# A change to a kernel

A Trainium2 kernel in raw Bass. Each change is traced through the code before it is run; then its result is given, and at the end why.

## The inputs

From the reference program:

~~~python
D_MODEL = 2048
BATCH = 1
SEQ = 256
DEPTH = 1
DEC_BATCH = 8
DEC_SEQ = 16
PAST_LEN = 256
CHUNK = 64
SWA_WIDTH = D_MODEL // 2
GLA_WIDTH = D_MODEL - SWA_WIDTH
SWA_HEAD_DIM = 64
SWA_HEADS = SWA_WIDTH // SWA_HEAD_DIM
SWA_KV_HEADS = max(1, SWA_HEADS // 8)
SWA_GROUP = SWA_HEADS // SWA_KV_HEADS
WINDOW = 128
WINDOW_CHUNKS = WINDOW // CHUNK
BAND = (WINDOW_CHUNKS + 1) * CHUNK
GLA_HEADS = 4
GLA_DV = GLA_WIDTH // GLA_HEADS
GLA_DK = GLA_DV // 2
GLA_GATE_RANK = 16
GLA_GATE_NORM = 16.0
GLA_BLOCK = 16
N_GROUPS = 4
EXPERTS_PER_GROUP = 8
N_EXPERTS = N_GROUPS * EXPERTS_PER_GROUP
TOP_K = 2
EXPERT_HIDDEN = D_MODEL // 4
MOE_BLOCK = 128
N_MOD = 6
EPS = 1e-6
NEG_INF = -1e30
IN_SIZES = (SWA_HEADS * SWA_HEAD_DIM, SWA_KV_HEADS * SWA_HEAD_DIM, SWA_KV_HEADS * SWA_HEAD_DIM,
            GLA_HEADS * GLA_DK, GLA_HEADS * GLA_DK, GLA_HEADS * GLA_DV, GLA_HEADS * GLA_DV,
            GLA_GATE_RANK)
D_IN = sum(IN_SIZES)
~~~

The reference program's inputs, by name, type and shape:

~~~text
x_prompt: float32 [1, 256, 2048]
x_sample: float32 [8, 16, 2048]
cache_swa_k: float32 [1, 8, 128, 2, 64]
cache_swa_v: float32 [1, 8, 128, 2, 64]
state_gla: float32 [1, 8, 4, 128, 256]
c_prompt: float32 [1, 2048]
c_sample: float32 [8, 2048]
g_mix_norm: float32 [1, 2048]
g_ffn_norm: float32 [1, 2048]
w_ada: float32 [1, 2048, 12288]
b_ada: float32 [1, 12288]
w_in: float32 [1, 2048, 4368]
attn_sinks: float32 [1, 16]
w_gla_gate: float32 [1, 16, 512]
b_gla_gate: float32 [1, 512]
g_gla_norm: float32 [1, 256]
w_out: float32 [1, 2048, 2048]
w_router_group: float32 [1, 2048, 4]
b_router_group: float32 [1, 4]
w_router_expert: float32 [1, 2048, 32]
b_router_expert: float32 [1, 32]
w_expert_gate: float32 [1, 32, 2048, 512]
w_expert_up: float32 [1, 32, 2048, 512]
w_expert_down: float32 [1, 32, 512, 2048]
g_final: float32 [2048]
~~~

## The kernel

This version passes the check below. Parts that the changes do not touch are left out, as marked.

~~~python
from contextlib import ExitStack
import concourse.bass as bass
from concourse import mybir
from concourse.alu_op_type import AluOpType as ALU
ACT = mybir.ActivationFunctionType
AX = mybir.AxisListType
F32 = mybir.dt.float32
I32 = mybir.dt.int32
U32 = mybir.dt.uint32
P = 128
D = 2048
KC = D // P
NT = 3
TOK = NT * P
NMOD = 6
# ... lines 16 to 19 left out
NE, GRP, EPG = 32, 4, 8
# ... lines 21 to 23 left out
QN = 512
# ... lines 25 to 28 left out
PRE = 8
RING = 12
# ... lines 31 to 33 left out
U_OUT = U_V + 16
U_MOE = U_OUT + 16
UE = 12
def wait_count(eng, sem, n):
    if not isinstance(n, int) or n > 0:
        eng.wait_ge(sem, n)
def peeled(eng, body, times, chain=None, per=0):
# ... lines 41 to 52 stand in the diff
    def __call__(self, ins):
        ins.then_inc(self.sem, 1)
        self.n += 1
        self.eng.wait_ge(self.sem, self.extra + self.n)
# ... lines 57 to 59 left out
    def wait(self):
        self.eng.wait_ge(self.sem, self.extra + self.n)
    def loop_from_one(self, per):
        self.n -= per
    def enter(self, i, per):
        self.at, self.per, self.extra = self.n, per, i * per
    def leave(self, times):
        assert self.n - self.at == self.per, (self.n - self.at, self.per)
        self.n, self.extra = self.at + times * self.per, 0
def encoder_step(nc, A, O):
    with ExitStack() as ctx:
        def sb(name, shape, dt=F32):
            return ctx.enter_context(nc.sbuf_tensor(name, shape, dt))
        def sem(name):
            return ctx.enter_context(nc.semaphore(name))
        ring = sb("ring", [P, RING * D])
        xbuf = sb("xbuf", [P, NT * D])
        hbuf = sb("hbuf", [P, KC * TOK])
        zbuf = sb("zbuf", [P, 16 * TOK])
        dbuf = sb("dbuf", [P, 2 * D])
        kva = sb("kva", [P, NT, 256])
        modr = sb("modr", [P, NMOD, QN])
# ... lines 82 to 87 left out
        ident = sb("ident", [P, P])
        tri_lt = sb("tri_lt", [P, P])
        ones = sb("ones", [P, P])
# ... lines 91 to 94 left out
        token = sb("token", [P, NT, 1])
        pair = sb("pair", [P, NT, 2])
        half = sb("half", [P, 1])
        half_off = sb("half_off", [P, 1])
        stat = sb("stat", [P, 64])
        rs = sb("rs", [P, 3, 4])
# ... lines 101 to 106 stand in the diff
        ov_f = hbuf[0:1, 4096:5120]
        ov_i = sb("ov_i", [1, 64], I32)
        cur = sb("cur", [P, 8, 1], I32)
        gcur, scur, ocur_i = cur[:, 0:2, :], cur[:, 2:4, :], cur[:, 4, :]
        ocur = stat[:, 56:60].unsqueeze(2)
        bank = [ctx.enter_context(nc.psum_tensor(f"bank{i}", [P, QN], F32)) for i in range(8)]
        h2_dram = nc.dram_tensor("h2_rows", (2 * TOK, D // 2), F32, kind="Internal").ap()
        y_dram = nc.dram_tensor("y_rows", (4 * TOK, D // 2), F32, kind="Internal").ap()
        mod_dram = nc.dram_tensor("mod_rows", (4, 9, D), F32, kind="Internal").ap()
        slots_dram = nc.dram_tensor("slot_table", (NE * TOK + P, 1), I32, kind="Internal").ap()
# ... lines 117 to 135 left out
        after = arena[:, 6272:6400]
# ... lines 137 to 148 left out
        PT = dbuf[:, 3072:4096].rearrange("p (u n) -> p u n", u=2)
# ... lines 150 to 169 left out
        kflat = kva[:, :, :].rearrange("p t c -> p (t c)")
        wr = kflat[:, 0:576].rearrange("p (k c) -> p k c", k=KC)
        br = kflat[:, 576:612]
        gbc = dbuf[:, :].rearrange("p (q c) -> p q c", q=2)
# ... lines 174 to 180 left out
        mods_free = modr[:, 0:3, :].rearrange("p m c -> p (m c)")
        rank_hot = mods_free[:, 0:384].rearrange("p (t q s) -> p t q s", t=NT, q=2)
        pick_val = mods_free[:, 512:896].rearrange("p (t q a e) -> p t q a e", t=NT, q=2, a=2)
        x1_parts = stat[:, 8:20].rearrange("p (t b) -> p t b", t=NT)
        xg = [zbuf[:, 1024 * u:1024 * u + 1024] for u in range(2)]
        xeT = [zbuf[:, 2048 + 1024 * u:3072 + 1024 * u].rearrange("p (c q s) -> p c q s", c=8, q=2)
               for u in range(2)]
        ysb = [zbuf[:, 4096 + 1024 * u:5120 + 1024 * u] for u in range(2)]
        sg = [hbuf[:, 256 * u:256 * u + 256] for u in range(2)]
        hid = [hbuf[:, 512 + 256 * u:768 + 256 * u] for u in range(2)]
# ... lines 191 to 199 stand in the diff
        pick_sb, mod_t = sem("pick_sb"), sem("mod_t")
        brow_in, brow_ps, bcol_sb, part_sb, ab_sb = (sem(n) for n in ("brow_in", "brow_ps", "bcol_sb", "part_sb", "ab_sb"))
        ident_ready, gate_zero, consts = sem("ident_ready"), sem("gate_zero"), sem("consts")
# ... lines 203 to 211 left out
        lg_ps, lg_ln, lg_sb = sem("lg_ps"), sem("lg_ln"), sem("lg_sb")
        cum_ps, cum_exp, qk_sb, a_ps, a_sb = sem("cum_ps"), sem("cum_exp"), sem("qk_sb"), sem("a_ps"), sem("a_sb")
        suf_ps, suf_exp, kk_sb, go_ps, gla_consts = sem("suf_ps"), sem("suf_exp"), sem("kk_sb"), sem("go_ps"), sem("gla_consts")
# ... lines 215 to 238 stand in the diff
        ch_v, ch_a, ch_p, ch_r = sem("ch_v"), sem("ch_a"), sem("ch_p"), sem("ch_r")
        w_ada, w_in, w_out = A["w_ada"][0], A["w_in"][0], A["w_out"][0]
        ada_v = w_ada.rearrange("(k p) (m c) -> p k m c", p=P, m=NMOD)
        in_v = w_in.rearrange("(k p) c -> p k c", p=P)
        out_v = w_out.rearrange("(k p) c -> p k c", p=P)
        eg_v = A["w_expert_gate"][0].rearrange("e (g p c) f -> p e g (c f)", g=2, c=8)
# ... lines 245 to 248 left out
        yout = [O["y_prompt"][0, 0:P, :], O["y_prompt"][0, P:2 * P, :],
                O["y_sample"].rearrange("b t d -> (b t) d")]
        y_rows = y_dram.rearrange("(k t p g) c -> t p k (g c)", k=2, t=NT, g=2)
        h2_rows = h2_dram.rearrange("(t p g) c -> t p (g c)", t=NT, g=2)
        ORDER = (2, 0, 1)
# ... lines 254 to 259 stand in the diff
        def slot_step(hf):
            for s in range(26):
                if 2 + 38 * s // 26 == hf:
# ... lines 263 to 272 left out
        block = ctx.enter_context(nc.Block())
        @block.sync
        def _(sp):
            sp.dma_start(crow[0:1, :], A["c_prompt"]).then_inc(c_in, 16)
            sp.dma_start(crow[1:9, :], A["c_sample"]).then_inc(c_in, 16)
            for t in range(2):
                sp.dma_start(x[:, t, :], A["x_prompt"][0, t * P:(t + 1) * P, :]).then_inc(x_in[t], 16)
            sp.dma_start(x[:, 2, :], A["x_sample"].rearrange("b t d -> (b t) d")).then_inc(x_in[2], 16)
            sp.dma_start(brow[0:32, :], A["b_ada"][0, 0:2 * D].rearrange("(k c) -> k c", c=P)).then_inc(brow_in, 16)
            sp.dma_start(brow[32:48, :], A["g_mix_norm"][0].rearrange("(k c) -> k c", c=P)).then_inc(brow_in, 16)
# ... lines 283 to 315 left out
            for i in range(28):
                n = U_T + i
                c = (QN, COL_QB, COL_QB + QN, COL_VB + 2 * QN, COL_VB + 3 * QN, COL_VB, COL_VB + QN)[i // 4]
                fetch_w(n, in_v[:, 4 * (i % 4):4 * (i % 4) + 4, c:c + QN], quad(w_slot(n)))
                for a in range(ada_by(i), ada_by(i + 1)):
                    fetch_row(a)
            for i in range(16):
                n, c = U_OUT + i, QN * (i // 4)
# ... lines 324 to 334 stand in the diff
                    if first:
                        if j < 4:
                            last = max(n for n in range(U_MOE) if w_slot(n) in (j, j + 1))
                            sp.wait_ge(unit_used, last + 1)
                        elif j == PRE:
                            sp.wait_ge(h2_v, 12)
                            sp.wait_ge(h2_out[1], 16)
                        else:
                            sp.wait_ge(h2T_ps, 8)
                            sp.wait_ge(h2_out[0], 16)
                    else:
                        sp.wait_ge(unit_used, U_MOE + UE * (e - 1) + j + 2)
                    half_v = (eg_v, eu_v, ed_v)[j // 4][:, bass.ds(e, 1), j % 4 // 2, :]
                    sp.dma_start(unit_pair(j), half_v.rearrange("p e f -> p (e f)")).then_inc(loaded[j], 16)
            for j in (4, 6):
                sp.wait_ge(kv_ps, 12)
                sp.wait_ge(sp_out, 16)
                sp.wait_ge(s_st[1], 64)
                sp.dma_start(unit_pair(j), eu_v[:, 0, j // 2 - 2, :]).then_inc(loaded[j], 16)
# ... lines 354 to 370 stand in the diff
            g = nc.gpsimd
            link(g.memset(ident[:, :], 0.0))
            link(g.affine_select(out=ident[:, :], in_=ident[:, :], compare_op=ALU.not_equal, fill=1.0, base=0,
                                 pattern=[[-1, P]], channel_multiplier=1))
            link(g.memset(stat[:, :], 0.0))
            g.memset(stat[:, 45:46], EPS).then_inc(ident_ready, 1)
# ... lines 377 to 474 left out
            g.affine_select(out=after, in_=after, compare_op=ALU.is_gt, fill=0.0, base=0,
                            pattern=[[-1, P]], channel_multiplier=1).then_inc(gla_consts, 1)
            pool.wait_ge(mods, 5)
            for q in range(4):
                g.dma_start(mod_dram[:, :, QN * q:QN * q + QN].rearrange("m r c -> r m c"),
                            modr[32 * q:32 * q + 9, 2:6, :]).then_inc(mod_out, 16)
# ... lines 481 to 486 left out
            g.dma_start(wr[:, :, 0:GRP], A["w_router_group"][0].rearrange("(k p) c -> p k c", p=P)).then_inc(router_in, 16)
            g.dma_start(wr[:, :, GRP:], A["w_router_expert"][0].rearrange("(k p) c -> p k c", p=P)).then_inc(router_in, 16)
            g.dma_start(br[:, 0:GRP], A["b_router_group"].broadcast_to([P, GRP])).then_inc(router_in, 16)
            g.dma_start(br[:, GRP:], A["b_router_expert"].broadcast_to([P, NE])).then_inc(router_in, 16)
            def spread_rows(prompt, sample, m, signal):
                row = mod_dram[m]
                if len(prompt.shape) == 3:
                    row = row.rearrange("r (b c) -> r b c", b=4)
                g.dma_start(prompt, row[0:1].broadcast_to([P] + list(prompt.shape[1:]))).then_inc(signal, 16)
# ... lines 496 to 501 stand in the diff
            g.dma_start(O["gla_state_prompt"][0, 0].rearrange("h k v -> k h v"),
                        state.rearrange("p (h v) -> p h v", h=GH)).then_inc(sp_out, 16)
            for u in range(2):
                pool.wait_ge(s_new, 4 * u + 8)
# ... lines 506 to 509 left out
            pool.wait_ge(s_new, 12)
            spread_rows(*gain_rows, 2, norm_in)
            spread_rows(*shift_rows, 1, norm_in)
            for i, t in enumerate(ORDER):
                pool.wait_ge(h2_v, 4 * i + 4)
                g.dma_start(h2_rows[t], h2[t]).then_inc(h2_out[t], 16)
            pool.wait_ge(unit_used, U_MOE)
# ... lines 517 to 525 left out
            def gather(idx, u):
                settle(0)
                g.indirect_dma_start(xg[u], None, h2_dram, bass.IndirectOffsetOnAxis(idx.bitcast(U32), 0),
                                     bounds_check=rows_max, oob_is_err=False).then_inc(gat[u], 16)
            def scatter(idx, u):
                settle(1)
                g.indirect_dma_start(y_dram, bass.IndirectOffsetOnAxis(idx.bitcast(U32), 0), ysb[u], None,
                                     bounds_check=pairs_max, oob_is_err=False).then_inc(sct[u], 16)
            def column(out, tab, c):
                link(g.tensor_copy(out, tab[:, bass.ds(c, 1)]))
# ... lines 536 to 552 stand in the diff
                    pool.wait_ge(y_v, 2 * i + (u + 1))
                    pool.wait_ge(y_a, 2 * i + (u + 1))
                    column(scur[:, u, :], stab, 2 * i + u)
# ... lines 556 to 591 stand in the diff
        def _(pe):
            mm, tr = nc.tensor.matmul, nc.tensor.transpose
# ... lines 594 to 600 left out
            tr(bank[6][:, 128:176], brow, ident[0:48, 0:48]).then_inc(brow_ps, 1)
# ... lines 602 to 609 left out
            def landed_w(n):
                pe.wait_ge(loaded[w_slot(n)], landing["w", n])
                return unit(w_slot(n))
            def landed_a(n):
                pe.wait_ge(loaded[a_slot(n)], landing["a", n])
# ... lines 615 to 1043 left out
            pe.wait_ge(x1, 5)
# ... lines 1045 to 1057 left out
            pe.wait_ge(x1, 6)
# ... lines 1059 to 1061 left out
            pe.wait_ge(hot_sb, 1)
            table(2)
            pe.wait_ge(hot_sb, 2)
            table(0)
# ... lines 1066 to 1072 stand in the diff
                for c in range(8):
                    last = tr(bank[c // 4][:, (c % 4) * P:(c % 4 + 1) * P], rows[:, c, :], ident[:, :])
                last.then_inc(eT_ps, 1)
            def expert_landed(j, e):
                j -= j % 2
                pe.wait_ge(loaded[j], 16 * loads[j] + 16 + e * 16)
            def up(u, e, t_need):
                pe.wait_ge(eT_v, t_need)
                pe.wait_ge(eT_a, t_need)
                for j in range(8):
                    expert_landed(j, e)
                    w = unit(j).rearrange("p (k f) -> p k f", k=4)
                    for kk_ in range(4):
                        k = 4 * (j % 4) + kk_
                        for q in range(2):
                            last = mm(bank[2 + u][64 * q:64 * q + 64, 256 * (j // 4):256 * (j // 4) + 256],
                                      xeT[u][:, k % 8, k // 8, :], w[:, kk_, 256 * q:256 * q + 256],
                                      start=(k == 0), stop=(k == KC - 1))
                    last.then_inc(unit_used, 1)
            def hidden_T(u, e):
                pe.wait_ge(hid_sb, e + 1)
                units = hid[u].rearrange("p (n c) -> p c n", c=2)
# ... lines 1095 to 1106 stand in the diff
                        for q in range(2):
                            last = mm(bank[5 + n][64 * q:64 * q + 64, :], hidT[u][:, k % 2, k // 2, :],
# ... lines 1109 to 1121 stand in the diff
            n_over = pe.value_load(ov_i[0:1, 0:1], min_val=0, max_val=NOVER)
# ... lines 1123 to 1134 stand in the diff
            af = nc.scalar.activation
            cp = nc.scalar.copy
            def inv_rms(sq, n_done, cols, out, n, root=rs):
                act.wait_ge(sq, n_done)
                af(root[:, 0, out], stat[:, cols], ACT.Ln, scale=1.0 / n, bias=stat[:, 45:46]).then_inc(rlog, 1)
                rcount[0] += 1
                act.wait_ge(rlog, rcount[0])
                af(root[:, 0, out], root[:, 0, out], ACT.Exp, scale=-0.5).then_inc(rstd, 1)
# ... lines 1143 to 1145 left out
            af(ctmp.rearrange("p k r -> p (k r)"), bank[5][:, 0:9 * KC], ACT.Exp, scale=-1.0).then_inc(c_exp, 1)
            for t in range(NT):
                act.wait_ge(x_in[t], 16)
# ... lines 1149 to 1152 left out
                af(hbuf[:, 0:D], x[:, t, :], ACT.Square, accum_out=stat[:, t:t + 1]).then_inc(xsq, 1)
# ... lines 1154 to 1189 left out
            def probs_copy(r):
# ... lines 1191 to 1193 left out
                src, dst = bank[6], PT[:, r % 2, :]
# ... lines 1195 to 1202 left out
            def values_copy(r):
                act.wait_ge(o_ps, r + 1)
                src = bank[4][:, 384:512]
# ... lines 1206 to 1261 left out
            def head_norms(t, p):
                n = 3 * p + t
                act.wait_ge(go_ps, n + 1)
                for hh in range(2):
                    last = af(ogsq[:, hh * DV:(hh + 1) * DV], bank[O_BANK[t]][:, hh * DV:(hh + 1) * DV], ACT.Square,
                              accum_out=hsum[:, 2 * n + hh:2 * n + hh + 1])
# ... lines 1268 to 1334 left out
            for n, G in enumerate(GROUPS):
                act.wait_ge(g_arg, n + 1)
                af(rt[:, G, 128:134], rt[:, G, 128:134], ACT.Exp).then_inc(g_exp, 1)
            def rows_copy(u, n):
                act.wait_ge(eT_ps, n + 1)
                cp(xeT[u][:, 4:8, :, :].rearrange("p c q s -> p (c q s)"), bank[1][:, :]).then_inc(eT_a, 1)
            def exp_gate(u, e):
                act.wait_ge(gu_ps_need(e)[0], gu_ps_need(e)[1])
                af(sg[u], bank[2 + u][:, 0:256], ACT.Exp, scale=-1.0).then_inc(gu_exp, 1)
# ... lines 1344 to 1392 stand in the diff
            v = nc.vector
            ts, tt, stt, cp = v.tensor_scalar, v.tensor_tensor, v.scalar_tensor_tensor, v.tensor_copy
# ... lines 1395 to 1423 left out
            for g in range(4):
                for m in range(2):
# ... lines 1426 to 1428 left out
                    src = bank[6][:, 36 * m:36 * m + 36].rearrange("p (c r) -> p c r", r=9)
# ... lines 1430 to 1656 left out
            gated_norm(1, 1)
            gated_norm(2, 1)
# ... lines 1659 to 1665 stand in the diff
                return tt(xs, xs, mul_tmp[:, t, :], ALU.add)
            for b in range(3):
                dve.wait_ge(unit_used, U_OUT + 4 * b + 4)
                if b:
                    dve.wait_ge(x1, b)
                for t in range(NT):
                    last = residual(t, b)
                last.then_inc(x1, 1)
            def normed_rows(i):
                t = ORDER[i]
                if i < 2:
                    dve.wait_ge(out_ps, i + 1)
                else:
                    dve.wait_ge(unit_used, U_MOE)
                dve.wait_ge(x1, 3 + i)
                residual(t, 3).then_inc(x1, 1)
                dve.wait_ge(x1sq, 10 + i)
                v.tensor_reduce(stat[:, t:t + 1], x1_parts[:, t, :], AX.X, ALU.add).then_inc(x1sum, 1)
# ... lines 1684 to 1759 left out
            cp(stat[:, 44:45], stat[:, 0:1]).then_inc(tabs, 1)
            link(stt(rt[:, :, 142:144], rt[:, :, 88:90], float(TOK), rt[:, :, 140:142], ALU.mult, ALU.add))
            link(cp(dest_i[:, :].rearrange("p (q t) -> p t q", q=2), rt[:, :, 142:144]))
            cp(stat[:, 43:44], stat[:, 0:1]).then_inc(dest_rdy, 1)
            def rows_copy(u, n):
                dve.wait_ge(eT_ps, n + 1)
                cp(xeT[u][:, 0:4, :, :].rearrange("p c q s -> p (c q s)"), bank[0][:, :]).then_inc(eT_v, 1)
            def hidden(u, e):
                dve.wait_ge(gu_exp, e + 1)
# ... lines 1769 to 1771 left out
                tt(hid[u], sg[u], bank[2 + u][:, 256:512], ALU.mult).then_inc(hid_sb, 1)
            def y_copy(u, e, sct_need):
                dve.wait_ge(unit_used, U_MOE + UE + e * UE)
                wait_count(dve, sct[u], sct_need)
                cp(ysb[u][:, 0:QN], bank[5][:, :]).then_inc(y_v, 1)
            rows_copy(0, 0)
            dve.wait_ge(g_exp, 2)
            group_sum, pair_sum, second = rt[:, :, 136], rt[:, :, 137], rt[:, :, 132]
            link(v.tensor_reduce(group_sum, rt[:, :, 128:132], AX.X, ALU.add))
            link(ts(pair_sum, second, 1.0, None, ALU.add))
# ... lines 1782 to 1788 stand in the diff
            for w in range(1, TOK // W):
                link(stt(ex, cnt, float(w * W), ex, ALU.is_gt, ALU.add))
# ... lines 1791 to 1803 left out
            link(v.tensor_reduce(res[:, 1 + NOVER:1 + 2 * NOVER], le, AX.X, ALU.add))
            o = res[:, 1 + NOVER:1 + 2 * NOVER]
            link(tt(o, iota_e[0:1, 0:NOVER], o, ALU.subtract))
            link(ts(o, o, 1.0, float(W), ALU.add, ALU.mult))
            link(stt(o, res[:, 1:1 + NOVER], float(TOK), o, ALU.mult, ALU.add))
# ... lines 1809 to 1859 stand in the diff
        "w_expert_down", "g_final"]
_OUTS = [("y_prompt", (1, 256, 2048)), ("y_sample", (8, 16, 2048)), ("swa_k_prompt", (1, 1, 128, 2, 64)),
# ... lines 1862 to 1880 left out
~~~

## The check

Each version is built for the chip and then run in the instruction-level simulator with its race detector on. The run must end, and the outputs must be finite and agree with the reference within bounds. A version can fail by a data race, a semaphore race, a deadlock, NaN or inf, wrong values, a read of memory that it has not written, or a refusal by the build. The simulator fills memory that was never written with NaN and refuses most reads of bytes that still belong to an earlier tile. The race detector takes semaphore waits and drains, with what follows from them, as order. Queue order serves between TensorE's matmuls and transposes, except in the row-tile case below; on another engine it does not order a compute instruction's write after an earlier compute instruction's read, whatever the distance. It also counts as data races, when nothing orders them, two engines on one PSUM bank and 32-partition quadrant, reads included; two matmuls from different row tiles of one tiling mode into one bank and quadrant; and two Pool instructions in which different Q7 cores both read or both write the same 16 partitions, the cores being counted from each operand's start partition. A wait on an engine's compute instruction covers its earlier compute instructions. Most reads of SBUF or PSUM bytes last written under another tensor's name are refused, padding included.

## Change 1, to the kernel above

~~~diff
--- before.py
+++ after.py
@@ -41,12 +41,13 @@
     body(0)
     if chain:
         chain.loop_from_one(per)
-    with eng.Fori(1, times) as i:
+    with eng.Fori(1, times - 1) as i:
         if chain:
             chain.enter(i, per)
         body(i)
         if chain:
-            chain.leave(times)
+            chain.leave(times - 1)
+    body(times - 1)
 class Chain:
     def __init__(self, eng, sem):
         self.eng, self.sem, self.n, self.extra, self.at = eng, sem, 0, 0, 0
@@ -101,6 +102,7 @@
         rt = low[:, 0:NT * 256].rearrange("p (t c) -> p t c", t=NT)
         gtab = sb("gtab", [P, NE + 1])
         stab = sb("stab", [P, NE])
+        slot_pair = sb("slot_pair", [P, 1])
         dest_i = sb("dest_i", [P, 2 * NT], I32)
         tok_i = sb("tok_i", [P, 2 * NT], I32)
         gate = sb("gate", [P, 2, NT])
@@ -191,9 +193,18 @@
         hidT = [hbuf[:, 1024 + 256 * u:1280 + 256 * u].rearrange("p (c q s) -> p c q s", c=2, q=2)
                 for u in range(2)]
         gfin = hbuf[:, 2048:4096]
+        gate_half = hbuf[:, 5120:6144]
+        iota_p = mods_free[:, 0:2 * TOK]
+        hot = mods_free[:, 2 * TOK + 128:3 * TOK + 128]
+        mods_late = modr[:, 3:6, :].rearrange("p m c -> p (m c)")
+        diag = mods_late[:, 0:768].rearrange("p (q t n) -> p q t n", q=2, t=NT)
+        gate_row = mods_late[:, 768:1536]
+        zero = modr[:, 5, :]
+        hot2 = kflat
+        y_prompt = zbuf[:, 4096:5120]
         yk = [ring[:, 4096 * t:4096 * t + 4096].rearrange("p (k d) -> p k d", k=2) for t in range(NT)]
         sqf = ring[:, 12288:14336]
-        loaded = [sem(f"loaded{s}") for s in range(RING)]
+        loaded = [sem(f"loaded{s}") if s < PRE or s % 2 == 0 else None for s in range(RING)]
         unit_used, ada_used = sem("unit_used"), sem("ada_used")
         x_in = [sem("x_in0"), sem("x_in1"), sem("x_in_s")]
         c_in, small_in, cache_in, bias_in = (sem(n) for n in ("c_in", "small_in", "cache_in", "bias_in"))
@@ -215,24 +226,26 @@
         silu_sb, qs_sb, past_ps, past_sb = sem("silu_sb"), sem("qs_sb"), sem("past_ps"), sem("past_sb")
         s_in = [sem("s_in0"), sem("s_in1")]
         s_st = [sem("s_st0"), sem("s_st1")]
-        kv_ps, s_new, inter, sp_out = sem("kv_ps"), sem("s_new"), sem("inter"), sem("sp_out")
+        kv_ps, s_new, sp_out = sem("kv_ps"), sem("s_new"), sem("sp_out")
         osq, r_exp, og_sb, ogT_ps, ogT_sb = sem("osq"), sem("r_exp"), sem("og_sb"), sem("ogT_ps"), sem("ogT_sb")
         mod_out, gate_in, norm_in, gbc_in, ffn_in = (sem(n) for n in ("mod_out", "gate_in", "norm_in", "gbc_in", "ffn_in"))
-        x_in2, x1, x1sq, x1sum = sem("x_in2"), sem("x1"), sem("x1sq"), sem("x1sum")
-        out_ps, h2_v, hot_sb, table_ps, count_ps = sem("out_ps"), sem("h2_v"), sem("hot_sb"), sem("table_ps"), sem("count_ps")
+        x1, x1sq, x1sum = sem("x1"), sem("x1sq"), sem("x1sum")
+        out_ps, h2_v, hot_sb, table_ps = sem("out_ps"), sem("h2_v"), sem("hot_sb"), sem("table_ps")
         h2_out = [sem("h2_out0"), sem("h2_out1"), sem("h2_out2")]
         h2T_ps, h2T_sb, logit_ps = sem("h2T_ps"), sem("h2T_sb"), sem("logit_ps")
         g_arg, g_exp, rank_rdy, rank_ps, dest_rdy = sem("g_arg"), sem("g_exp"), sem("rank_rdy"), sem("rank_ps"), sem("dest_rdy")
         slots_init, slots_set, tabs = sem("slots_init"), sem("slots_set"), sem("tabs")
-        ov_rdy, xg_zero, gfin_in = sem("ov_rdy"), sem("xg_zero"), sem("gfin_in")
+        ov_rdy, gfin_in = sem("ov_rdy"), sem("gfin_in")
         gat = [sem("gat0"), sem("gat1")]
         sct = [sem("sct0"), sem("sct1")]
         eT_ps, eT_v, eT_a = sem("eT_ps"), sem("eT_v"), sem("eT_a")
-        gu_ps, gu_exp, hid_sb, hT_ps, hT_sb = sem("gu_ps"), sem("gu_exp"), sem("hid_sb"), sem("hT_ps"), sem("hT_sb")
-        y_v, y_a, moe_done, y_gated = sem("y_v"), sem("y_a"), sem("moe_done"), sem("y_gated")
+        gu_exp, hid_sb, hT_ps, hT_sb = sem("gu_exp"), sem("hid_sb"), sem("hT_ps"), sem("hT_sb")
+        y_v, y_a, y_gated = sem("y_v"), sem("y_a"), sem("y_gated")
+        y_zero, gates_sb, diag_sb, rows_ps, hot_rdy, iota_rdy = (sem(n) for n in ("y_zero", "gates_sb", "diag_sb", "rows_ps", "hot_rdy", "iota_rdy"))
+        early, block_rdy, last_rdy, y2_rdy = sem("early"), sem("block_rdy"), sem("last_rdy"), sem("y2_rdy")
+        over_ps, over_x, late_ps = sem("over_ps"), sem("over_x"), sem("late_ps")
         yk_in = [sem("yk_in0"), sem("yk_in1"), sem("yk_in2")]
-        fin_rs, fin_mul = sem("fin_rs"), sem("fin_mul")
-        fin_sum, fin_sq, fin_rdy, fin_out = sem("fin_sum"), sem("fin_sq"), sem("fin_rdy"), sem("fin_out")
+        fin_sum, fin_rdy, fin_out = sem("fin_sum"), sem("fin_rdy"), sem("fin_out")
         rlog, rstd = sem("rlog"), sem("rstd")
         ocur_rdy = sem("ocur_rdy")
         ocur_in, router_in = sem("ocur_in"), sem("router_in")
@@ -254,6 +267,7 @@
         TR_BANKS = (6, 7, 0, 1)
         GROUPS = (slice(2, 3), slice(0, 2))
         LOGITS = {2: (2, 0), 0: (5, 0), 1: (5, 64)}
+        LATE_BANKS = ((0, 1, 2, 3), (4, 7, 5, 6), (0, 1, 2, 3))
         RANKS = {2: (3, 0), 0: (4, 0), 1: (4, 32)}
         O_BANK, ST_BANK, M_BANK = (3, 4, 7), (5, 6), (5, 6, 5)
         STEPS = [(t, 4 * half + m) for half in range(2) for t in range(2) for m in range(4)]
@@ -324,11 +338,11 @@
                 if i == 4:
                     sp.wait_ge(ogT_ps, 6)
                     sp.wait_ge(og_sb, 6)
-                    sp.dma_start(x[:, 0, :], A["x_prompt"][0, 0:P, :]).then_inc(x_in2, 16)
-                    sp.dma_start(x[:, 2, :], A["x_sample"].rearrange("b t d -> (b t) d")).then_inc(x_in2, 16)
+                    sp.dma_start(x[:, 0, :], A["x_prompt"][0, 0:P, :]).then_inc(x_in[0], 16)
+                    sp.dma_start(x[:, 2, :], A["x_sample"].rearrange("b t d -> (b t) d")).then_inc(x_in[2], 16)
                 if i == 8:
                     sp.wait_ge(kv_ps, 12)
-                    sp.dma_start(x[:, 1, :], A["x_prompt"][0, P:2 * P, :]).then_inc(x_in2, 16)
+                    sp.dma_start(x[:, 1, :], A["x_prompt"][0, P:2 * P, :]).then_inc(x_in[1], 16)
                 fetch_w(n, out_v[:, 4 * (i % 4):4 * (i % 4) + 4, c:c + QN], quad(w_slot(n)))
             def expert(e, first):
                 for j in (0, 2, 8, 10) if first else range(0, UE, 2):
@@ -354,17 +368,37 @@
             expert(0, True)
             with sp.Fori(1, NE) as e:
                 expert(e, False)
+            def rows_back(t):
+                sp.dma_start(yk[t], y_rows[t]).then_inc(yk_in[t], 16)
+            for t in range(NT):
+                sp.wait_ge(unit_used, U_MOE + UE * (NE - 1) + 2 * t + 2)
+                if t == 0:
+                    sp.wait_ge(sct[0], 16 * 16)
+                    sp.wait_ge(sct[1], 16 * 15)
+                rows_back(t)
             sp.wait_ge(ov_rdy, 1)
             n_over = sp.value_load(ov_i[0:1, 0:1], min_val=0, max_val=NOVER)
+            sp.wait_ge(yk_in[2], 16)
             with sp.If(n_over > 0):
+                sp.wait_ge(early, 2)
                 with sp.Fori(0, n_over) as i:
                     e = sp.value_load(ov_i[0:1, bass.ds(i + 1, 1)], min_val=0, max_val=NE - 1)
                     for j in range(0, UE, 2):
                         sp.wait_ge(unit_used, U_MOE + UE * (NE - 1) + UE * i + j + 2)
                         half_v = (eg_v, eu_v, ed_v)[j // 4][:, bass.ds(e, 1), j % 4 // 2, :]
                         sp.dma_start(unit_pair(j), half_v.rearrange("p e f -> p (e f)")).then_inc(loaded[j], 16)
+                sp.wait_ge(last_rdy, 1)
+                rows_back(2)
+                sp.wait_ge(yk_in[2], 32)
             with sp.Else():
                 sp.nop()
+            sp.nop().then_inc(y2_rdy, 1)
+            for t in range(NT):
+                for hh in range(2):
+                    c = slice(1024 * hh, 1024 * hh + 1024)
+                    sp.wait_ge(fin_rdy, 2 * t + hh + 1)
+                    sp.dma_start(yout[t][:, c], x[:, t, c]).then_inc(fin_out, 16)
+            sp.wait_ge(fin_out, 32 * NT)
         @block.gpsimd
         def _(pool):
             link = Chain(pool, ch_p)
@@ -496,6 +530,9 @@
                 for b in range(DEC_B):
                     g.dma_start(sample[DEC_T * b:DEC_T * b + DEC_T], row[b + 1:b + 2].broadcast_to([DEC_T] + list(sample.shape[1:]))).then_inc(signal, 16)
             pool.wait_ge(mod_out, 64)
+            link(g.memset(zero, 0.0))
+            g.dma_start(y_dram.rearrange("(p n) (b c) -> p (n b) c", p=P, c=QN),
+                        zero.unsqueeze(1).broadcast_to([P, 8 * NT, QN])).then_inc(y_zero, 16)
             pool.wait_ge(unit_used, U_OUT)
             spread_rows(gsb[:, :, 0, :], gsb[:, :, 1, :], 0, gate_in)
             pool.wait_ge(s_new, 4)
@@ -536,17 +573,20 @@
             column(gcur[:, 0, :], gtab, 0)
             gather(gcur[:, 0, :], 0)
             pool.wait_ge(logit_ps, NT)
+            g.iota(iota_p, [[1, 2 * TOK]], base=0, channel_multiplier=0,
+                   allow_small_or_imprecise_dtypes=True).then_inc(iota_rdy, 1)
             spread_rows(gbc[:, 0, :], gbc[:, 1, :], 3, gbc_in)
+            for q in range(2):
+                g.dma_start(gate_half[64 * q:64 * q + 64, :],
+                            mod_dram[3, 0:1, 1024 * q:1024 * q + 1024].broadcast_to([64, 1024])).then_inc(gbc_in, 16)
             pool.wait_ge(x1, 6)
             g.dma_start(gfin, A["g_final"].unsqueeze(0).broadcast_to([P, D])).then_inc(gfin_in, 16)
-            pool.wait_ge(slots_init, 16)
-            pool.wait_ge(dest_rdy, 1)
-            for c in range(2 * NT):
-                g.indirect_dma_start(slots_dram, bass.IndirectOffsetOnAxis(dest_i[:, c:c + 1].bitcast(U32), 0),
-                                     tok_i[:, c:c + 1], None).then_inc(slots_set, 16)
+            pool.wait_ge(y_zero, 16)
             pool.wait_ge(tabs, 2)
             def expert_rows(i):
                 for u in range(2):
+                    if isinstance(i, int) and 2 * i + u == NE - 1:
+                        return
                     wait_count(pool, eT_ps, 2 * i + u)
                     column(gcur[:, 1 - u, :], gtab, 2 * i + (u + 1))
                     gather(gcur[:, 1 - u, :], 1 - u)
@@ -556,36 +596,30 @@
                     scatter(scur[:, u, :], u)
             peeled(pool, expert_rows, NE // 2, link, 8)
             link.wait()
-            pool.wait_ge(gat[0], 16 * 17)
+            pool.wait_ge(gat[1], 16 * 16)
+            pool.wait_ge(sct[0], 16 * 16)
+            pool.wait_ge(sct[1], 16 * 15)
+            pool.wait_ge(slots_init, 16)
+            pool.wait_ge(dest_rdy, 1)
             pool.wait_ge(ov_rdy, 1)
-            pool.wait_ge(sct[0], 16 * 16)
-            pool.wait_ge(sct[1], 16 * 16)
-            pool.wait_ge(slots_set, 16 * 2 * NT)
             n_over = pool.value_load(ov_i[0:1, 0:1], min_val=0, max_val=NOVER)
             with pool.If(n_over > 0):
+                for c in range(2 * NT):
+                    g.indirect_dma_start(slots_dram, bass.IndirectOffsetOnAxis(dest_i[:, c:c + 1].bitcast(U32), 0),
+                                         tok_i[:, c:c + 1], None).then_inc(slots_set, 16)
+                pool.wait_ge(slots_set, 16 * 2 * NT)
                 with pool.Fori(0, n_over) as i:
-                    link.enter(i, 2)
+                    link.enter(i, 1)
                     at = pool.value_load(ov_i[0:1, bass.ds(i + 1 + NOVER, 1)], min_val=0, max_val=NE * TOK)
+                    pool.wait_ge(block_rdy, i + 1)
                     for q in range(2):
                         g.dma_start(cur[64 * q:64 * q + 64, 4, :], slots_dram[bass.ds(at, W), :]).then_inc(ocur_in, 16)
                     pool.wait_ge(ocur_rdy, i + 1)
                     gather(gcur[:, 0, :], 0)
-                    pool.wait_ge(y_v, NE + 1 + i)
-                    pool.wait_ge(y_a, NE + 1 + i)
-                    scatter(scur[:, 0, :], 0)
                     link.wait()
-                    pool.wait_ge(sct[0], 16 * 17 + 16 * i)
-                    pool.wait_ge(gat[0], 16 * 18 + 16 * i)
+                    pool.wait_ge(gat[0], 16 * 17 + 16 * i)
             with pool.Else():
                 pool.nop()
-            pool.nop().then_inc(moe_done, 1)
-            for t in range(NT):
-                pool.wait_ge(fin_rdy, t + 1)
-                if t < 2:
-                    g.tensor_tensor(x[:, t, :], x[:, t, :], gfin, ALU.mult).then_inc(fin_mul, 1)
-                    pool.wait_ge(fin_mul, t + 1)
-                g.dma_start(yout[t], x[:, t, :]).then_inc(fin_out, 16)
-            pool.wait_ge(fin_out, 16 * NT)
             pool.wait_ge(sp_out, 16)
             pool.wait_ge(kv_out, 64)
         @block.tensor
@@ -1066,7 +1100,7 @@
             table(1).then_inc(table_ps, 1)
             for j in range(NT):
                 last = mm(bank[6][:, 0:NE], ones[:, :], rt[:, ORDER[j], 96:128], start=(j == 0), stop=(j == NT - 1))
-            last.then_inc(count_ps, 1)
+            last.then_inc(table_ps, 1)
             def rows_T(u, e, gat_need):
                 pe.wait_ge(gat[u], gat_need)
                 rows = xg[u].rearrange("p (n c) -> p c n", c=8)
@@ -1095,12 +1129,12 @@
                 for c in range(2):
                     last = tr(bank[4][:, c * P:(c + 1) * P], units[:, c, :], ident[:, :])
                 last.then_inc(hT_ps, 1)
-            def down(u, e):
+            def down(u, e, copied=None):
                 pe.wait_ge(hT_sb, e + 1)
                 if isinstance(e, int) and e == 0:
                     pe.wait_ge(ov_rdy, 1)
-                wait_count(pe, y_v, e)
-                wait_count(pe, y_a, e)
+                wait_count(pe, y_v, e if copied is None else copied)
+                wait_count(pe, y_a, e if copied is None else copied)
                 for k in range(4):
                     expert_landed(8 + k, e)
                     for n in range(2):
@@ -1109,13 +1143,32 @@
                                       unit(8 + k)[:, 1024 * q + QN * n:1024 * q + QN * n + QN],
                                       start=(k == 0), stop=(k == 3))
                     last.then_inc(unit_used, 1)
+            def gate_rows():
+                pe.wait_ge(diag_sb, 1)
+                for q, b in ((0, 3), (1, 7)):
+                    for t in range(NT):
+                        last = mm(bank[b][:, 128 + t * P:256 + t * P], ones[:, :], diag[:, q, t, :], start=True, stop=True)
+                    last.then_inc(rows_ps, 1)
+            def back_to_tokens(t, n, b, more):
+                r = slice(64 * (n // 2), 64 * (n // 2) + 64)
+                src = ysb[1] if t == 2 else y_prompt
+                if more:
+                    for k in range(2):
+                        mm(bank[b][:, :], diag[:, k, t, :], yk[t][:, k, QN * n:QN * n + QN], start=(k == 0), stop=False)
+                return mm(bank[b][:, :], hot[r, t * P:t * P + P], src[r, QN * (n % 2):QN * (n % 2) + QN],
+                          start=not more, stop=True)
             rows_T(0, 0, 16)
             def two_experts(i):
                 for u in range(2):
                     e = 2 * i + u
+                    if isinstance(i, int) and e == 1:
+                        pe.wait_ge(gates_sb, 1)
                     up(u, e, e + 1)
-                    rows_T(1 - u, e + 1, 16 * i + 16 * (1 + u))
+                    if not (isinstance(i, int) and e == NE - 1):
+                        rows_T(1 - u, e + 1, 16 * i + 16 * (1 + u))
                     hidden_T(u, e)
+                    if isinstance(i, int) and e == 0:
+                        gate_rows()
                     down(u, e)
             peeled(pe, two_experts, NE // 2)
             pe.wait_ge(ov_rdy, 1)
@@ -1123,12 +1176,26 @@
             with pe.If(n_over > 0):
                 with pe.Fori(0, n_over) as i:
                     e = i + NE
-                    rows_T(0, e + 1, 16 * 18 + 16 * i)
-                    up(0, e, e + 2)
+                    pe.wait_ge(block_rdy, i + 1)
+                    pe.wait_ge(hot_rdy, i + 1)
+                    for t in range(NT):
+                        for n in range(4):
+                            wait_count(pe, over_x, 12 * i + 4 * t + n)
+                            back_to_tokens(t, n, 7, False).then_inc(over_ps, 1)
+                    rows_T(0, e, 16 * 17 + 16 * i)
+                    up(0, e, e + 1)
                     hidden_T(0, e)
-                    down(0, e)
+                    down(0, e, 2 * i + NE + 1)
             with pe.Else():
                 pe.nop()
+            pe.wait_ge(last_rdy, 1)
+            for t in range(NT):
+                if t == 2:
+                    pe.wait_ge(y2_rdy, 1)
+                for n in range(4):
+                    if t == 2:
+                        pe.wait_ge(fin_sum, n + 1)
+                    back_to_tokens(t, n, LATE_BANKS[t][n], t == 2).then_inc(late_ps, 1)
         @block.scalar
         def _(act):
             link = Chain(act, ch_a)
@@ -1344,49 +1411,68 @@
             def gu_ps_need(e):
                 return unit_used, U_MOE + 8 + e * UE
             def y_copy(u, e, sct_need):
-                act.wait_ge(hT_ps, e + 1)
-                cp(hidT[u].rearrange("p c q s -> p (c q s)"), bank[4][:, 0:256]).then_inc(hT_sb, 1)
                 act.wait_ge(unit_used, U_MOE + UE + e * UE)
                 wait_count(act, sct[u], sct_need)
                 cp(ysb[u][:, QN:2 * QN], bank[6][:, :]).then_inc(y_a, 1)
             for t in range(NT):
                 act.wait_ge(h2_out[t], 16)
             rows_copy(0, 0)
+            def gated(t):
+                act.wait_ge(yk_in[t], 16)
+                af(yk[t][:, 0, :], yk[t][:, 0, :], ACT.Copy, scale=gate[:, 0, t:t + 1]).then_inc(y_gated, 1)
+            def last_rows(e, block):
+                act.wait_ge(unit_used, U_MOE + UE + e * UE)
+                cp(ysb[1][:, 0:QN], bank[5][:, :]).then_inc(y_a, 1)
+                act.wait_ge(y_v, NE + 2 * block)
+                cp(ysb[1][:, QN:2 * QN], bank[6][:, :]).then_inc(y_a, 1)
+            def hidden_copy(u, e):
+                act.wait_ge(hT_ps, e + 1)
+                cp(hidT[u].rearrange("p c q s -> p (c q s)"), bank[4][:, 0:256]).then_inc(hT_sb, 1)
             def two_experts(i):
                 for u in range(2):
                     e = 2 * i + u
                     exp_gate(u, e)
-                    rows_copy(1 - u, e + 1)
-                    y_copy(u, e, 16 * i)
+                    if isinstance(i, int) and e == 0:
+                        rows_copy(1 - u, e + 1)
+                        hidden_copy(u, e)
+                        act.wait_ge(y_zero, 16)
+                        for q, b in ((0, 3), (1, 7)):
+                            act.wait_ge(rows_ps, q + 1)
+                            last = cp(gate_row[:, TOK * q:TOK * q + TOK], bank[b][:, 128:512])
+                        last.then_inc(gates_sb, 1)
+                        y_copy(u, e, 0)
+                    elif isinstance(i, int) and e == NE - 1:
+                        hidden_copy(u, e)
+                        gated(0)
+                        act.wait_ge(sct[1], 16 * 15)
+                        last_rows(e, 0)
+                        gated(1)
+                    else:
+                        rows_copy(1 - u, e + 1)
+                        hidden_copy(u, e)
+                        y_copy(u, e, 16 * i)
             peeled(act, two_experts, NE // 2)
             act.wait_ge(ov_rdy, 1)
             n_over = act.value_load(ov_i[0:1, 0:1], min_val=0, max_val=NOVER)
             with act.If(n_over > 0):
                 with act.Fori(0, n_over) as i:
-                    rows_copy(0, i + NE + 1)
+                    rows_copy(0, i + NE)
                     exp_gate(0, i + NE)
-                    y_copy(0, i + NE, 16 * 16 + 16 * i)
+                    hidden_copy(0, i + NE)
+                    last_rows(i + NE, i + 1)
             with act.Else():
                 act.nop()
-            act.wait_ge(moe_done, 1)
-            for t in range(NT):
-                nc.scalar.dma_start(yk[t], y_rows[t]).then_inc(yk_in[t], 16)
-            def gated(t):
-                act.wait_ge(yk_in[t], 16)
-                af(yk[t][:, 0, :], yk[t][:, 0, :], ACT.Copy, scale=gate[:, 0, t:t + 1]).then_inc(y_gated, 1)
-            gated(0)
-            gated(1)
-            for t in range(NT):
-                act.wait_ge(fin_sum, t + 1)
-                if t:
-                    act.wait_ge(fin_sq, t)
-                af(sqf, x[:, t, :], ACT.Square, accum_out=stat[:, t:t + 1]).then_inc(fin_sq, 1)
-                inv_rms(fin_sq, t + 1, slice(t, t + 1), slice(t, t + 1), D)
-                if t == 0:
-                    gated(2)
-                if t < 2:
-                    act.wait_ge(fin_rs, t + 1)
-                    af(x[:, t, :], x[:, t, :], ACT.Copy, scale=rs[:, 0, t:t + 1]).then_inc(fin_rdy, 1)
+            def late_squares(t):
+                for n in range(4):
+                    act.wait_ge(fin_sum, 4 * t + n + 1)
+                    act.wait_ge(x1sq, 12 + 4 * t + n)
+                    af(sqf[:, 0:QN], x[:, t, QN * n:QN * n + QN], ACT.Square, accum_out=x1_parts[:, t, n:n + 1]).then_inc(x1sq, 1)
+            late_squares(0)
+            late_squares(1)
+            inv_rms(x1sum, 4, slice(0, 1), slice(0, 1), D)
+            inv_rms(x1sum, 5, slice(1, 2), slice(1, 2), D)
+            late_squares(2)
+            inv_rms(x1sum, 6, slice(2, 3), slice(2, 3), D)
         @block.vector
         def _(dve):
             link = Chain(dve, ch_v)
@@ -1659,7 +1745,8 @@
             for n in range(8):
                 sample_states(n)
             dve.wait_ge(gate_in, 144)
-            dve.wait_ge(x_in2, 48)
+            for t in range(NT):
+                dve.wait_ge(x_in[t], 32)
             def residual(t, b):
                 xs = x[:, t, QN * b:QN * b + QN]
                 link(tt(mul_tmp[:, t, :], bank[3 * (b % 2) + t][:, :], gsb[:, b, t // 2, :], ALU.mult))
@@ -1782,7 +1869,9 @@
             link(tt(group_sum, group_sum, pair_sum, ALU.mult))
             link(v.reciprocal(gate[:, 0, :], group_sum))
             link(tt(gate[:, 1, :], gate[:, 0, :], second, ALU.mult))
-            dve.wait_ge(count_ps, 1)
+            d = ident[:, :].unsqueeze(1).unsqueeze(1).broadcast_to([P, 2, NT, P])
+            tt(diag, d, gate[:, :, :].unsqueeze(3).broadcast_to([P, 2, NT, P]), ALU.mult).then_inc(diag_sb, 1)
+            dve.wait_ge(table_ps, 2)
             cnt = bank[6][0:1, 0:NE]
             ex, cum, tmp = ov_f[:, 0:32], ov_f[:, 32:64], ov_f[:, 64:96]
             link(v.memset(ex, 0.0))
@@ -1809,51 +1898,115 @@
             link(cp(res[:, 0:1], cum[:, 31:32]))
             link(cp(ov_i[:, 0:1 + 2 * NOVER], res[:, 0:1 + 2 * NOVER]))
             cp(ov_i[:, 60:61], ov_i[:, 0:1]).then_inc(ov_rdy, 1)
+            def slot_gates():
+                link(stt(hot2, iota_p, slot_pair[:, 0:1], gate_row, ALU.is_equal, ALU.mult))
+                tt(hot, hot2[:, 0:TOK], hot2[:, TOK:2 * TOK], ALU.add).then_inc(hot_rdy, 1)
+            def last_rows(e, block):
+                dve.wait_ge(unit_used, U_MOE + UE + e * UE)
+                tt(y_prompt[:, QN:2 * QN], bank[6][:, :], gate_half[:, QN:2 * QN], ALU.mult).then_inc(y_v, 1)
+                dve.wait_ge(y_a, NE + 2 * block)
+                tt(y_prompt[:, 0:QN], bank[5][:, :], gate_half[:, 0:QN], ALU.mult).then_inc(y_v, 1)
+            def early_sum(t):
+                y0, y1 = yk[t][:, 0, :], yk[t][:, 1, :]
+                dve.wait_ge(y_gated, t + 1)
+                link(stt(y0, y1, gate[:, 1, t:t + 1], y0, ALU.mult, ALU.add))
+            def early_add(t):
+                y0 = yk[t][:, 0, :]
+                link(tt(y0, y0, gbc[:, 0, :], ALU.mult))
+                tt(x[:, t, :], x[:, t, :], y0, ALU.add).then_inc(early, 1)
+            late_tmp = [xg[1][:, 0:QN], xg[1][:, QN:2 * QN], zbuf[:, 3072:3584], zbuf[:, 3584:4096]]
+            def add_rows(t, n, b, chain):
+                xs = x[:, t, QN * n:QN * n + QN]
+                if t < 2:
+                    return tt(xs, xs, bank[b][:, :], ALU.add)
+                chain(tt(late_tmp[n], bank[b][:, :], gbc[:, 1, QN * n:QN * n + QN], ALU.mult))
+                return tt(xs, xs, late_tmp[n], ALU.add)
             def two_experts(i):
                 for u in range(2):
                     e = 2 * i + u
                     hidden(u, e)
-                    rows_copy(1 - u, e + 1)
-                    y_copy(u, e, 16 * i)
+                    if isinstance(i, int) and e == 0:
+                        rows_copy(1 - u, e + 1)
+                        y_copy(u, e, 0)
+                        dve.wait_ge(iota_rdy, 1)
+                        dve.wait_ge(gates_sb, 1)
+                        link(ts(slot_pair[:, :], stab[:, NE - 1:NE], half[:, 0:1], 0.5, ALU.subtract, ALU.mult))
+                        slot_gates()
+                    elif isinstance(i, int) and e == NE - 1:
+                        dve.wait_ge(gbc_in, 176)
+                        early_sum(0)
+                        early_add(0)
+                        dve.wait_ge(sct[0], 16 * 16)
+                        last_rows(e, 0)
+                    else:
+                        rows_copy(1 - u, e + 1)
+                        y_copy(u, e, 16 * i)
             peeled(dve, two_experts, NE // 2, link, 6)
             dve.wait_ge(ov_rdy, 1)
             n_over = dve.value_load(ov_i[0:1, 0:1], min_val=0, max_val=NOVER)
+            dve.wait_ge(hot_rdy, 1)
+            dve.wait_ge(y_v, NE + 1)
+            dve.wait_ge(y_a, NE + 1)
+            links = link.n
             with dve.If(n_over > 0):
+                early_sum(1)
+                early_add(1)
+                dve.wait_ge(early, 2)
                 with dve.Fori(0, n_over) as i:
-                    link.enter(i, 8)
+                    link.enter(i, 13)
+                    cp(stat[:, 43:44], stat[:, 0:1]).then_inc(block_rdy, 1)
+                    for t in range(NT):
+                        for n in range(4):
+                            dve.wait_ge(over_ps, 12 * i + 4 * t + n + 1)
+                            add_rows(t, n, 7, link).then_inc(over_x, 1)
+                    dve.wait_ge(over_x, 12 * i + 12)
                     dve.wait_ge(ocur_in, 32 * i + 32)
                     a0, m0 = ocur[:, 0, :], ocur[:, 1, :]
                     link(cp(a0, ocur_i))
+                    link(cp(slot_pair[:, :], a0[:, :]))
                     link(ts(m0, a0, float(TOK), -float(TOK), ALU.is_ge, ALU.mult))
                     link(tt(m0, m0, a0, ALU.add))
                     link(ts(m0, m0, 2.0, half[:, 0:1], ALU.mult, ALU.add))
-                    link(ts(a0, a0, 2.0, half[:, 0:1], ALU.mult, ALU.add))
-                    cp(gcur[:, 0, :], m0)
-                    cp(scur[:, 0, :], a0).then_inc(ocur_rdy, 1)
-                    rows_copy(0, i + NE + 1)
+                    cp(gcur[:, 0, :], m0).then_inc(ocur_rdy, 1)
+                    slot_gates()
+                    rows_copy(0, i + NE)
                     hidden(0, i + NE)
-                    y_copy(0, i + NE, 16 * 16 + 16 * i)
+                    last_rows(i + NE, i + 1)
+                    dve.wait_ge(hot_rdy, i + 2)
+                    dve.wait_ge(y_v, 2 * i + NE + 3)
+                    dve.wait_ge(y_a, 2 * i + NE + 3)
+                cp(stat[:, 43:44], stat[:, 0:1]).then_inc(last_rdy, 1)
             with dve.Else():
-                dve.nop()
+                link.n, link.extra = links, 0
+                cp(stat[:, 43:44], stat[:, 0:1]).then_inc(last_rdy, 1)
+                early_sum(1)
+                early_add(1)
             fin = Chain(dve, ev_v)
             fin.n = 8
             dve.wait_ge(gfin_in, 16)
-            dve.wait_ge(gbc_in, 144)
+            def add_late(t):
+                if t < 2:
+                    dve.wait_ge(early, t + 1)
+                for n in range(4):
+                    dve.wait_ge(late_ps, 4 * t + n + 1)
+                    add_rows(t, n, LATE_BANKS[t][n], fin).then_inc(fin_sum, 1)
+            def squares_sum(t):
+                dve.wait_ge(x1sq, 16 + 4 * t)
+                v.tensor_reduce(stat[:, t:t + 1], x1_parts[:, t, :], AX.X, ALU.add).then_inc(x1sum, 1)
             def normed(t):
                 refine(t + 11, slice(t, t + 1), slice(t, t + 1), D)
-                if t < 2:
-                    dve.nop().then_inc(fin_rs, 1)
-                    return
-                stt(x[:, t, :], x[:, t, :], rs[:, 0, t:t + 1], gfin, ALU.mult, ALU.mult).then_inc(fin_rdy, 1)
-            for t in range(NT):
-                y0, y1 = yk[t][:, 0, :], yk[t][:, 1, :]
-                dve.wait_ge(y_gated, t + 1)
-                fin(stt(y0, y1, gate[:, 1, t:t + 1], y0, ALU.mult, ALU.add))
-                fin(tt(y0, y0, gbc[:, t // 2, :], ALU.mult))
-                tt(x[:, t, :], x[:, t, :], y0, ALU.add).then_inc(fin_sum, 1)
-                if t:
-                    normed(t - 1)
-            normed(NT - 1)
+                for hh in range(2):
+                    c = slice(1024 * hh, 1024 * hh + 1024)
+                    stt(x[:, t, c], x[:, t, c], rs[:, 0, t:t + 1], gfin[:, c], ALU.mult, ALU.mult).then_inc(fin_rdy, 1)
+            add_late(0)
+            add_late(1)
+            squares_sum(0)
+            squares_sum(1)
+            normed(0)
+            normed(1)
+            add_late(2)
+            squares_sum(2)
+            normed(2)
 _INS = ["x_prompt", "x_sample", "cache_swa_k", "cache_swa_v", "state_gla", "c_prompt", "c_sample", "g_mix_norm",
         "g_ffn_norm", "w_ada", "b_ada", "w_in", "attn_sinks", "w_gla_gate", "b_gla_gate", "g_gla_norm", "w_out",
         "w_router_group", "b_router_group", "w_router_expert", "b_router_expert", "w_expert_gate", "w_expert_up",
~~~

### Trace

1. Hunks in order.
- `peeled`: Fori stops at `times - 1`; the last trip becomes a Python body.
- Allocation: `slot_pair`; views `gate_half` (hbuf 5120:6144), `iota_p`, `hot`, `diag`, `gate_row`, `zero` (modr), `hot2` (kva), `y_prompt` (zbuf 4096:5120); odd `loaded` from 9 are None.
- Semaphores: 11 go, 13 come. `LATE_BANKS` is new. `x_in2` folds into `x_in`.
- Sync: reads `yk` back, stores halves of x.
- Pool: zeroes `y_dram`, iota, `gate_half`; slot scatters move under If; expert 31 and overflow lose their scatter.
- TensorE: `gate_rows` in banks 3 and 7, `back_to_tokens` in bank 7, then in `LATE_BANKS`.
- ScalarE and VectorE: split bodies, `last_rows`, `early_*`, late sums.

2. Does peeling keep the chains' counts? Pool has 8 per trip: `leave(15)` gives base + 120, and the last body continues with `extra` 0. VectorE's first body has two links beyond the six (`slot_pair`, `hot2`). After it n = n0+8; `loop_from_one(6)` gives n0+2, and trip 1 adds 6: n0+8. The counts agree.

3. Overflow chains. VectorE `link.enter(i, 13)`: 4 from `add_rows` at t=2, 5 for slot arithmetic, 1 in `slot_gates`, 3 in `hidden` (half of the loop's 6). That makes 13. Pool drops from 2 to 1 with the scatter gone; four columns plus four settles account for the loop's 8. The Else resets `link.n = links`.

4. Gather counts. The first gather plus 15 from bodies 0..14 put `gat[0]` at 256; the last body returns before a 17th. Its u=0 makes `gat[1]` 256. The overflow gather reaches 272, matching `16 * 17 + 16 * i`. Transposes for experts 0..31 make `eT_ps` 32; overflow asks `e + 1` = 33.

5. Scatters: even experts 0..30 give `sct[0]` 256, odd 1..29 give `sct[1]` 240. The sync queue waits for both before `rows_back`. Could it read unwritten rows of expert 31? The zero DMA covers 128 x 24 x 512 elements, all 1536 x 1024, and `pool.wait_ge(y_zero, 16)` precedes every scatter.

6. `yk[t]` covers ring units 2t and 2t+1. Rows return after `U_MOE + UE * 31 + 2t + 2`, when expert 31 has used those units. Under overflow, weights overwrite yk[0] and yk[1]; `sp.wait_ge(early, 2)` follows both `early_add` calls. yk[2] is fetched again after `last_rdy`, with yk_in[2] at 32 before `y2_rdy`.

7. Does expert 31 deadlock? ScalarE runs `exp_gate`, `hidden_copy`, `gated(0)`. VectorE runs `hidden`, then waits for y_gated 1. yk_in[0] needs only expert 31's first units and expert 30's scatter, which needs y_v and y_a at 31. None waits on expert 31's output.

8. Bank swap in `last_rows`: VectorE reads bank 6 (y_v 32) while ScalarE reads bank 5 (y_a 32). VectorE waits `NE + 2 * block` = 32 before bank 5, ScalarE y_v 32 before bank 6. Both end at 33, so the two engines never share a bank. Overflow trip 0 ends at 35, and trip 1's `down` asks 2+33 = 35.

9. Gate rows: bank 3 is next written by `up(1, 1)`, which waits for `gates_sb`. Bank 7 is not used by the printed expert loop. ScalarE copies 384 columns into `gate_row`; `zero` is modr row 5, overlapping it at mods_late 1024:1536. `act.wait_ge(y_zero, 16)` stands before the copies.

10. Is `iota_p` written over live data? It covers mods_free 0:768, thus `rank_hot` 0:384 and part of `pick_val`. Pool first copies from `gtab`, a product of those operands. The wait guarding gtab lies in omitted lines; a tabs wait there would put PE's table reads first. The printed `logit_ps` wait alone would not do so, but the gtab read cannot precede the tables in the passing kernel.

11. Other aliases. `diag` takes mods_late 0:768 after the mod_out DMA. `gate_half` is filled after `logit_ps` is NT, beyond gfin and ov_f, and `gbc_in` totals 9 x 16 + 2 x 16 = 176. `hot` starts at 896, where pick_val ends. `mul_tmp` and some other views are not printed, so their addresses cannot be checked.

12. Row tiles. `back_to_tokens` uses K=64, rows 0 for n=0,1 and 64 for n=2,3. The Trainium skill's PSUM page says different row tiles must not write one bank at once. Overflow puts all in bank 7, but each waits `over_x` 12i+4t+n, after VectorE consumed the previous one. Late t=0 uses banks 0..3, t=1 banks 4,7,5,6; t=2 reuses bank n with the same row tile, after `fin_sum` n+1. Its accumulation starts on the first K=128 matmul and stops on the last.

13. Does the value path hold? `slot_pair` is a pair index k*384+token, equal to gate_row's layout; `hot` sums the two k halves. For t<2 the prompt modulation is in `y_prompt`; for t=2 it comes after PSUM through gbc[:, 1]. Partitions 64..127 carry columns 1024.., as `gate_half` does. Empty slots match no iota entry if their sentinel is 768 or more; stale finite rows times zero give zero.

14. Rewriting hazards. `hot` is rewritten only after all 12 over_ps. `slot_gates` rewrites `hot2` after `hot_rdy`. ScalarE rewrites ysb[1] after unit_used from a later PE matmul, so after PE's reads. `late_tmp` lies in xg[1] and xeT[1], spent with expert 31. Each x update waits for `early` or `over_x`.

15. Late sums: x1sq is 12 before, x1sum 3. ScalarE waits 12+4t+n; VectorE reduces at 16+4t, and inv_rms asks 4, 5, 6. VectorE adds t=2 after normalising 0 and 1, as ScalarE expects. fin_rdy reaches 6 and fin_out 96, both waited for.

16. `x_in` reuse: second loads follow og_sb/ogT_ps, downstream of the first waits; VectorE asks 32 of each. `table_ps` 2 replaces `count_ps`, in PE order. `diag`'s operands have three free dimensions on SBUF. Semaphores grow by two and SBUF by one small column; the totals cannot be formed.

17. No printed line gives a fault. The riskiest access is TensorE's read of `hot`, `y_prompt` and `ysb[1]` while blocks reuse them; `pe.wait_ge(block_rdy, i + 1)`, `over_ps` and `last_rdy` close it. The residual doubt is hidden aliases of modr and the semaphore total. The forecast is a pass.

Verdict before the run: it passes the check (chance of passing: 75 in 100).

### Result

The version passed the check.

## Why change 1 passed

A near version failed with a data race:

~~~text
PsumBankConflict: PSUM bank conflict (core 0): DVE READ(bank5) and the earlier Activation READ(bank5) both use PSUM bank 5, partitions 0-31, and nothing orders them: the earlier instruction is Activation instruction #413 and engine DVE is only synchronized with Activation instructions through #412.
Prior Instruction I-5149 : ACT TensorCopy wait:S[unit_used]>=437 out=[dt.float32@zbuf_set+5120:[[6144, 128], [1, 512]]] in=[dt.float32@bank5_set:[[512, 128], [1, 512]]] 
[cut]
~~~

From that version to this one (the hunks that bear on the fault; 3 others are left out):

~~~diff
--- before.py
+++ after.py
@@ -1130,10 +1130,10 @@
                     last = tr(bank[4][:, c * P:(c + 1) * P], units[:, c, :], ident[:, :])
                 last.then_inc(hT_ps, 1)
-            def down(u, e):
+            def down(u, e, copied=None):
                 pe.wait_ge(hT_sb, e + 1)
                 if isinstance(e, int) and e == 0:
                     pe.wait_ge(ov_rdy, 1)
-                wait_count(pe, y_v, e)
-                wait_count(pe, y_a, e)
+                wait_count(pe, y_v, e if copied is None else copied)
+                wait_count(pe, y_a, e if copied is None else copied)
                 for k in range(4):
                     expert_landed(8 + k, e)
@@ -1186,5 +1186,5 @@
                     up(0, e, e + 1)
                     hidden_T(0, e)
-                    down(0, e)
+                    down(0, e, 2 * i + NE + 1)
             with pe.Else():
                 pe.nop()
@@ -1421,9 +1421,9 @@
                 act.wait_ge(yk_in[t], 16)
                 af(yk[t][:, 0, :], yk[t][:, 0, :], ACT.Copy, scale=gate[:, 0, t:t + 1]).then_inc(y_gated, 1)
-            def last_rows(e):
+            def last_rows(e, block):
                 act.wait_ge(unit_used, U_MOE + UE + e * UE)
-                for n in range(2):
-                    last = cp(ysb[1][:, QN * n:QN * n + QN], bank[5 + n][:, :])
-                last.then_inc(y_a, 1)
+                cp(ysb[1][:, 0:QN], bank[5][:, :]).then_inc(y_a, 1)
+                act.wait_ge(y_v, NE + 2 * block)
+                cp(ysb[1][:, QN:2 * QN], bank[6][:, :]).then_inc(y_a, 1)
             def hidden_copy(u, e):
                 act.wait_ge(hT_ps, e + 1)
@@ -1902,8 +1902,9 @@
                 link(stt(hot2, iota_p, slot_pair[:, 0:1], gate_row, ALU.is_equal, ALU.mult))
                 tt(hot, hot2[:, 0:TOK], hot2[:, TOK:2 * TOK], ALU.add).then_inc(hot_rdy, 1)
-            def last_rows(e):
+            def last_rows(e, block):
                 dve.wait_ge(unit_used, U_MOE + UE + e * UE)
-                tt(y_prompt[:, 0:QN], bank[5][:, :], gate_half[:, 0:QN], ALU.mult)
                 tt(y_prompt[:, QN:2 * QN], bank[6][:, :], gate_half[:, QN:2 * QN], ALU.mult).then_inc(y_v, 1)
+                dve.wait_ge(y_a, NE + 2 * block)
+                tt(y_prompt[:, 0:QN], bank[5][:, :], gate_half[:, 0:QN], ALU.mult).then_inc(y_v, 1)
             def early_sum(t):
                 y0, y1 = yk[t][:, 0, :], yk[t][:, 1, :]
@@ -1945,6 +1946,6 @@
             n_over = dve.value_load(ov_i[0:1, 0:1], min_val=0, max_val=NOVER)
             dve.wait_ge(hot_rdy, 1)
-            dve.wait_ge(y_v, NE)
-            dve.wait_ge(y_a, NE)
+            dve.wait_ge(y_v, NE + 1)
+            dve.wait_ge(y_a, NE + 1)
             links = link.n
             with dve.If(n_over > 0):
@@ -1971,8 +1972,8 @@
                     rows_copy(0, i + NE)
                     hidden(0, i + NE)
-                    last_rows(i + NE)
+                    last_rows(i + NE, i + 1)
                     dve.wait_ge(hot_rdy, i + 2)
-                    dve.wait_ge(y_v, i + NE + 1)
-                    dve.wait_ge(y_a, i + NE + 1)
+                    dve.wait_ge(y_v, 2 * i + NE + 3)
+                    dve.wait_ge(y_a, 2 * i + NE + 3)
                 cp(stat[:, 43:44], stat[:, 0:1]).then_inc(last_rdy, 1)
             with dve.Else():
~~~

The easiest place to break is the last expert's copy-out. ScalarE and VectorE both need full rows of banks 5 and 6: one makes plain rows in `ysb[1]`, the other gated rows in `y_prompt`.

In the near version both passed the same `unit_used` wait and started on bank 5. Its message names the ScalarE read of bank 5 (`unit_used` >= 437, output at zbuf+5120, which is `ysb[1][:, 0:QN]`) and a DVE read of bank 5 that nothing orders. The DVE instruction's text is cut; likely it is the removed `tt(y_prompt[:, 0:QN], bank[5][:, :], ...)`.

The passing version starts VectorE on bank 6. Each engine then crosses over only when the other has finished: `dve.wait_ge(y_a, NE + 2 * block)` and `act.wait_ge(y_v, NE + 2 * block)`. Both counts stand at 31, become 32 after the first halves and 33 after the second, so block 0 is exact.

The doubled increments are carried into `down(0, e, 2 * i + NE + 1)` and the `NE + 1` and `2 * i + NE + 3` waits. In the first overflow block the old `down` wait of 32 would no longer cover the second halves by itself, though `pe.wait_ge(block_rdy, i + 1)` already follows VectorE's waits for both counts at 33 (not run).

The rule, reads against reads included, comes from the check and the message; the Trainium skill's PSUM page agrees and measures such pairs as errors on trn2.

The trace in hindsight. The forecast was right. Step 8 decided it, with correct counts, though step 17 called another access the riskiest.

Step 7 is false in "needs only expert 31's first units and expert 30's scatter": sync also waits `sct[1]` at 240, expert 29's scatter. No cycle follows.

Step 12 is false in "reuses bank n with the same row tile": t=2 first issues two K=128 matmuls; only its third has K=64.

Step 14 is false in "Each x update waits for `early` or `over_x`": `add_late(2)` skips `early` and itself waits on `late_ps`.

Steps 3, 10 and 13 rested partly on left-out lines. The pass settles step 17's doubts about hidden aliases and the semaphore total for this build and run. Whether the overflow branch ran is not shown.

To carry over. When two engines are both made to read the same PSUM banks after one matmul group, check that each bank's two reads are ordered by a wait. If the fix adds increments, recount every later wait on those semaphores.
